# A change to a kernel

A Trainium2 kernel in Tile. Each change is traced through the code before it is run; then its result is given, and at the end why.

## The inputs

From the reference program:

~~~python
D_MODEL = 1024
BATCH = 1
SEQ = 128
DEPTH = 2
DEC_BATCH = 1
DEC_SEQ = 512
PAST_LEN = 128
GRID_W = 64
HEAD_DIM = 64
N_HEADS = D_MODEL // HEAD_DIM
N_KV_HEADS = N_HEADS // 4
NA_KH = 8
NA_KW = 16
D_FF = ((8 * D_MODEL // 3 + 127) // 128) * 128
CONV_W = 3
Q_BLOCK = 128
ROPE_BASE = 10000.0
EPS = 1e-6
N_MIXERS = 2
kernel_name = 'hybrid_na_gqa_diffusion_step'
_drawn_inputs = setup_inputs
def setup_inputs(seed: int = 0) -> dict:
    key = jax.random.key(seed)
    ks = jax.random.split(key, 24)
    n_a = (DEPTH + N_MIXERS - 1) // N_MIXERS
    n_b = DEPTH // N_MIXERS
    f32 = jnp.float32
    D = D_MODEL
    def nrm(k, shape, scale):
        return jax.random.normal(k, shape, f32) * scale
    def gain(k, shape):
        return 1.0 + 0.1 * jax.random.normal(k, shape, f32)
    return {
        'x_prompt': nrm(ks[0], (BATCH, SEQ, D), 1.0),
        'x_sample': nrm(ks[1], (DEC_BATCH, DEC_SEQ, D), 1.0),
        'cache_na_k': nrm(ks[2], (DEC_BATCH, n_a, PAST_LEN, N_HEADS, HEAD_DIM), 1.0),
        'cache_na_v': nrm(ks[3], (DEC_BATCH, n_a, PAST_LEN, N_HEADS, HEAD_DIM), 1.0),
        'cache_gqa_k': nrm(ks[4], (DEC_BATCH, n_b, PAST_LEN, N_KV_HEADS, HEAD_DIM), 1.0),
        'cache_gqa_v': nrm(ks[5], (DEC_BATCH, n_b, PAST_LEN, N_KV_HEADS, HEAD_DIM), 1.0),
        'c': nrm(ks[6], (DEC_BATCH, D), 1.0),
        'c_ctx': nrm(ks[7], (D,), 1.0),
        'ada_w': nrm(ks[8], (DEPTH, D, 6 * D), 0.5 * D ** -0.5),
        'ada_b': nrm(ks[9], (DEPTH, 6 * D), 0.02),
        'norm_mix_pre': gain(ks[10], (DEPTH, D)),
        'norm_mix_post': gain(ks[11], (DEPTH, D)),
        'norm_ffn_pre': gain(ks[12], (DEPTH, D)),
        'norm_ffn_post': gain(ks[13], (DEPTH, D)),
        'na_w_qkv': nrm(ks[14], (n_a, D, 3 * N_HEADS * HEAD_DIM), D ** -0.5),
        'na_w_o': nrm(ks[15], (n_a, N_HEADS * HEAD_DIM, D), (N_HEADS * HEAD_DIM) ** -0.5),
        'na_rpb': nrm(ks[16], (n_a, N_HEADS, 2 * NA_KH - 1, 2 * NA_KW - 1), 0.5),
        'gqa_w_qkv': nrm(ks[17], (n_b, D, (N_HEADS + 2 * N_KV_HEADS) * HEAD_DIM), D ** -0.5),
        'gqa_w_o': nrm(ks[18], (n_b, N_HEADS * HEAD_DIM, D), (N_HEADS * HEAD_DIM) ** -0.5),
        'gqa_q_norm': gain(ks[19], (n_b, HEAD_DIM)),
        'gqa_k_norm': gain(ks[20], (n_b, HEAD_DIM)),
        'ffn_w_up': nrm(ks[21], (DEPTH, D, 2 * D_FF), D ** -0.5),
        'ffn_conv_w': nrm(ks[22], (DEPTH, CONV_W, 2 * D_FF), CONV_W ** -0.5),
        'ffn_conv_b': nrm(jax.random.fold_in(ks[22], 1), (DEPTH, 2 * D_FF), 0.02),
        'ffn_w_down': nrm(ks[23], (DEPTH, D_FF, D), D_FF ** -0.5),
    }
def setup_inputs(seed=0):
    import zlib
    import numpy as np
    out = dict(_drawn_inputs(seed))
    spreads = {}
    factors = {'gqa_q_norm': 7.793, 'ffn_conv_b': 5.625}
    for name, (base, spread) in spreads.items():
        noise = np.random.default_rng([zlib.crc32(name.encode()), seed]).standard_normal(out[name].shape)
        drawn = base * np.exp(spread * noise) if base else spread * noise
        out[name] = __import__('jax').numpy.asarray(drawn.astype(out[name].dtype))
    for name, factor in factors.items():
        out[name] = (out[name] * factor).astype(out[name].dtype)
    return out
~~~

## The kernel

This version passes the check below. Parts that the changes do not touch are left out, as marked.

~~~python
from collections import deque
from contextlib import ExitStack
from itertools import chain
import numpy as np
import concourse.bass as bass
import concourse.tile as tile
from concourse import mybir
from concourse._compat import with_exitstack
F32 = mybir.dt.float32
F32R = mybir.dt.float32r
BF16 = mybir.dt.bfloat16
AF = mybir.ActivationFunctionType
# ... lines 13 to 16 left out
P = 128
D = 1024
KC = D // P
NS = 512
NP = 128
T = NS + NP
# ... lines 23 to 25 left out
KVH = 4
# ... lines 27 to 37 left out
NPK = 6
NAR = 2
OW = {0: 0, 2: 1, 4: 2}
OEARLY = 2
TH = 322
PLAIN = 2
NC = 3
QKH = (slice(0, 256), slice(256, T))
CTX = 2
ORDER0 = "f f f t0 s0 f s1 t1 f f t2 f a f f s2 s3 f f f f f".split()
ORDER = (
    "f f t0 s0 f s1 t1 f f t2 f a f f s2 s3 f f f f f f".split(),
    "p0 f f t0 s0 f s1 t1 f t2 p1 f f f v a p2 s2 s3 f f f".split(),
)
ORDER2 = (
    "t0 s0 s1 f f f t1 f f t2 f s2 f s3 f f f f f f f".split(),
# ... lines 54 to 60 stand in the diff
PU0 = 6
LAST = {(10, 6): 1, (8, 6): 3, (5, 6): 3, (1, 6): 3, (1, 5): 1}
HALF = (slice(0, 512), slice(512, D))
DLEAD = 3
DPRE = (8, 10, 12, 14)
KP = (2, 2, 2, 2, 1)
GORDER = ("s0 p v s1 t0".split(), "s0 l1 l2 t0 s1 t1 t2".split())
def raw_ap(ap, offset, dims):
    return bass.AP(tensor=ap.tensor, offset=ap.offset + offset, ap=[list(d) for d in dims])
class Banks:
    def __init__(self):
        self.free, self.held, self.first = deque(), {}, None
    def add(self, pool, n):
        self.free.extend((pool, i) for i in range(n))
        self.last = pool
    def drop(self, n):
# ... lines 77 to 79 left out
    def get(self, name):
        b = next((f for f in self.free if f[0] is self.first), self.free[0])
        self.free.remove(b)
        t = b[0].tile([P, 512], F32, tag=f"b{b[1]}", name=name, bufs=1)
        self.held[id(t)] = (b, t)
        return t
    def put(self, t):
        self.free.append(self.held.pop(id(t))[0])
@with_exitstack
def hybrid_step(ctx: ExitStack, tc: tile.TileContext, A, O):
# ... lines 90 to 96 left out
    def mm(*a, **k):
        pe(nc.tensor.matmul(*a, **k))
    def turn(*a, **k):
        pe(nc.tensor.transpose(*a, **k))
    def f32(t):
        return t.bitcast(F32)
    def pool(name, bufs=1, side="left", **k):
        return tc.tile_pool(name=name, bufs=bufs, side=side, reuse_waits="tile", **k)
    cst = ctx.enter_context(pool("cst"))
    wp = ctx.enter_context(pool("wp", 4))
    sm = ctx.enter_context(pool("sm", 4))
    dr = ctx.enter_context(tc.tile_pool(name="dr", bufs=1, space=DRAM))
    bk = Banks()
# ... lines 110 to 114 left out
    cc = wp.tile([40, P], F32, tag="wr", name="cc")
    def const_loads():
        nc.sync.dma_start(cc[0:8, :], A["c"].rearrange("o (k p) -> (o k) p", p=P))
        nc.sync.dma_start(cc[8:16, :], A["c_ctx"].rearrange("(k p) -> k p", p=P))
        nc.sync.dma_start(cc[16:32, :], A["ada_b"][0, 0:2048].rearrange("(k p) -> k p", p=P))
        nc.sync.dma_start(cc[32:40, :], A["norm_mix_pre"][0].rearrange("(k p) -> k p", p=P))
        nc.sync.dma_start(ident, A["k_ident"])
    mhalf = cst.tile([P, 1], F32, name="mhalf")
    nc.gpsimd.memset(mhalf, -0.5)
    scolp = cst.tile([P, 2 * KC + 30], F32, name="scolp")
    nc.gpsimd.memset(scolp, 0.0)
    zero_f = scolp[:, 2 * KC : 2 * KC + 8]
    cws = [cst.tile([P, 4, 2 * FC], F32, name=f"cw{l}") for l in range(2)]
    nc.scalar.activation(cws[0][:, 0, 0:1], mhalf, AF.Silu)
    modrow = [
        [dr.tile([2, D], F32, name=f"modrow_{l}_{i}") for i in range(6)] for l in range(2)
    ]
    xres = [[dr.tile([P, D], F32, name=f"xres_{s}_{t}") for t in range(NT)] for s in range(3)]
    def x_in(t):
        return A["x_sample"][0, t * P : (t + 1) * P, :] if t < 4 else A["x_prompt"][0]
    def wsplit(src, a, b, low=None, own=None, pin=False, after=None):
        q = own or wp
        raw = wp.tile([P, a, b], F32, tag="wr", name="wr")
        nc.sync.dma_start(raw, src)
        hi = q.tile([P, a, b], F32R, tag="wh", name="wh")
        i = nc.scalar.copy(hi, raw)
        lo = q.tile([P, a, b], F32R, tag="wl", name="wl")
        j = (low or nc.vector).tensor_sub(lo, raw, f32(hi))
# ... lines 143 to 151 left out
    def passes(acc, st, w, first, last):
        for n, (x, y) in enumerate(((st[0], w[0]), (st[0], w[1]), (st[1], w[0]))):
            mm(acc, x, y, start=first and n == 0, stop=last and n == 2)
# ... lines 155 to 162 left out
    def new_hT(hpool):
        return [hpool.tile([P, KC, GAP], F32R, name=f"hT{i}") for i in range(2)]
    class Halves:
        EDGE = (0, 190, TH)
        def __init__(self, keep, tmp):
            self.B = {n: [keep.tile([P, 4, TH], F32R, name=f"B{n}{i}") for i in range(2)] for n in ("11", "21")}
            self.h = tmp.tile([P, KC, 2 * TH], F32, name="hF")
# ... lines 170 to 173 left out
        def put(self, q, tv, col0):
            dst = self.h[:, 4 * q : 4 * q + 4, col0 : col0 + P]
            w = max(0, min(P, TH - col0))
            if w:
                hi, lo = (x[:, :, col0 : col0 + w] for x in self.B[("11", "21")[q]])
                nc.scalar.copy(hi, tv[:, :, 0:w])
            nc.scalar.copy(dst, tv)
            def rest():
                if w:
                    nc.vector.tensor_sub(lo, tv[:, :, 0:w], f32(hi))
            return rest
# ... lines 185 to 187 left out
        def parts(self, n, src, c0=0, c1=TH):
            hi, lo = (x[:, :, c0:c1] for x in self.B[n])
            nc.scalar.copy(hi, src)
# ... lines 191 to 208 left out
    def ada_work(p, rawp, group, steps, todo, wait=1, sizes=()):
# ... lines 210 to 215 left out
        loads = deque((l, idx, k) for l, idx in todo for k in range(KC))
        raws = deque()
        def load():
            if loads:
                l, idx, k = loads.popleft()
                raw = rawp.tile([P, D], F32, tag="wr", name="wr")
                nc.sync.dma_start(raw, A["ada_w"][l, k * P : k * P + P, idx * D : idx * D + D])
                raws.append((l, idx, k, raw))
# ... lines 224 to 228 left out
        while raws:
            n = min(len(raws), next(sizes, len(raws)))
            for _ in range(n):
                l, idx, k, raw = raws.popleft()
                if k == 0:
                    for q in range(2):
                        nc.sync.dma_start(bias[q::32, :], quarters(A["ada_b"][l, idx * D : idx * D + D]))
                        if idx in gain_of:
                            nc.sync.dma_start(gr[q::32, :], quarters(A[gain_of[idx]][l]))
                    ps = bk.get("ada")
                for j in range(4):
                    mm(ps[32 * j : 32 * j + 32, 0:256], scolp[:, 2 * k : 2 * k + 32], raw[:, 256 * j : 256 * j + 256],
                       start=k == 0, stop=k == KC - 1)
                if k < KC - 1:
                    continue
                orow = p.tile([P, 256], F32, tag="arow", name="arow")
                nc.vector.tensor_add(orow, ps[:, 0:256], bias)
                bk.put(ps)
                if idx in gain_of:
                    nc.vector.scalar_tensor_tensor(
                        orow, orow, 1.0 if idx in (1, 4) else 0.0, gr, op0=ALU.add, op1=ALU.mult
                    )
                for q in range(2):
                    nc.scalar.dma_start(quarters(modrow[l][idx][q]), orow[q::32, :])
# ... lines 253 to 259 left out
    class Finish:
# ... lines 261 to 268 left out
        def mod_tile(self, l, i, cond):
            t = self.mp.tile([P, D], F32, tag="mod", name="mod")
            nc.sync.dma_start(t, modrow[l][i][cond].partition_broadcast(P))
            return t
        def ahead(self, t):
# ... lines 274 to 279 left out
            xo = self.np.tile([P, D], F32, tag="xo", name="xo")
            nc.sync.dma_start(xo, self.xold(t))
            self.xo[t] = xo
        def stat(self, y, first=None):
            junk = self.np.tile([P, 512], BF16, tag="junk", name="junk")
            ss = sm.tile([P, 1], F32, name="sso", bufs=12)
            self.stat_ins = nc.scalar.activation(junk, y, AF.Square, accum_out=ss)
            v = sm.tile([P, 1], F32, name="v0", bufs=12)
            nc.gpsimd.tensor_scalar(
                v, ss, 1.0 / D, EPS if first is None else first, op0=ALU.mult, op1=ALU.add
# ... lines 290 to 295 left out
        def sums(self, t, y0, y1, v0):
            if t not in self.xo:
                self.ahead(t)
            xm = self.xmp.tile([P, D], F32, tag="xm", name="xm")
# ... lines 300 to 303 left out
            bk.put(y0)
            bk.put(y1)
# ... lines 306 to 338 left out
        def turns(self, t):
# ... lines 340 to 342 left out
            for q in range(2):
                tr = bk.get("tr")
                tv = tr.rearrange("p (a b) -> p a b", a=4)
                for j in range(4):
                    turn(tv[:, j, :], xm[:, (4 * q + j) * P : (4 * q + j + 1) * P], ident)
                if isinstance(self.hT, Halves):
                    lows.append((self.hT.put(q, tv, col0), tr))
                    continue
                hs = self.hT[0][:, 4 * q : 4 * q + 4, col0 : col0 + P]
                nc.scalar.copy(hs, tv)
                lows.append((q, tr, tv, hs))
            def low():
                if isinstance(self.hT, Halves):
                    for rest, tr in lows:
                        rest()
                        bk.put(tr)
                    return
                for q, tr, tv, hs in lows:
                    nc.vector.tensor_sub(self.hT[1][:, 4 * q : 4 * q + 4, col0 : col0 + P], tv, f32(hs))
                    bk.put(tr)
            return low
        def end(self, t, y0, y1, v0):
# ... lines 365 to 368 left out
            return lambda: self.turns(t)()
    r_na = ExitStack()
    opool = r_na.enter_context(pool("o0", 1, "right"))
    of0 = [opool.tile([P, T], F32, name=f"of{p}") for p in range(KC)]
# ... lines 373 to 376 left out
    wqkv = A["na_w_qkv"][0]
    def na_v_tile():
        return vpool.tile([P, 6, 4, HD], F32, tag="vt", name="vt", bufs=2)
    def na_v_put(vt, c, src):
        nc.scalar.copy(vt[:, c], src.rearrange("p (a d) -> p a d", a=4))
    def na_v_cache(vts, g):
        vc = vpool.tile([P, 256], F32, tag="vc", name="vc", bufs=1)
        nc.scalar.dma_start(
            vc, A["cache_na_v"][0, 0][:, 4 * g : 4 * g + 4, :].rearrange("t h d -> t (h d)")
        )
        na_v_put(vts, 5, vc)
    def na_v_out(g, src):
        vo = vpool.tile([P, 256], F32, tag="vc", name="vo", bufs=1)
        nc.scalar.copy(vo, src)
# ... lines 391 to 394 left out
    with ExitStack() as s:
        sp = s.enter_context(pool("st"))
        xts = []
        def x_load(t):
            xt = sp.tile([P, D], F32, name=f"x0_{t}")
            if t < 4:
                nc.sync.dma_start(xt, raw_ap(A["x_sample"], 16 * t * D, [[D, 16], [GW * D, 8], [1, D]]))
            else:
                nc.sync.dma_start(xt, x_in(t))
            xts.append(xt)
# ... lines 405 to 408 left out
        ct = bk.get("ct")
# ... lines 410 to 414 left out
        bk.put(ct)
        for q in range(2):
            nc.vector.tensor_copy(scolp[:, q : 2 * KC : 2], scol[:, 8 * q : 8 * q + 8])
        xT = sp.tile([P, KC, T], F32, name="xT")
        gcol = sp.tile([P, KC, 2], F32, name="gcol")
        hcol = sp.tile([P, KC, 2], F32, name="hcol")
        def x_norm(t):
            xt = xts[t]
            ss = sm.tile([P, 1], F32, name="ss")
            junk = sp.tile([P, D], BF16, tag="junk", name="junk0")
            nc.scalar.activation(junk, xt, AF.Square, accum_out=ss)
            r = rstd_of(ss, D)
            nc.vector.tensor_scalar(xt, xt, r, None, op0=ALU.mult)
        def x_turn(t):
            for q in range(2):
                tr = bk.get("tr")
                tv = tr.rearrange("p (a b) -> p a b", a=4)
                for j in range(4):
                    turn(tv[:, j, :], xts[t][:, (4 * q + j) * P : (4 * q + j + 1) * P], ident)
                dst = xT[:, 4 * q : 4 * q + 4, t * P : t * P + P]
                if q:
                    nc.vector.tensor_copy(dst, tv)
                else:
                    nc.scalar.copy(dst, tv)
                bk.put(tr)
        def mod_load(i):
            out = {}
            for n in range(2):
                for h in range(2):
                    out[n, h] = sp.tile([P, 4, 256], F32, tag="wf", name="wf", bufs=7)
                    nc.sync.dma_start(out[n, h], rows(A["ada_w"][0], 4 * h, 4, D - D * n + 256 * i, 256))
            return out
        def mod_rows(i, ws):
            row = bk.get("row")
            for (n, h), w in ws.items():
                for j in range(4):
                    k = 4 * h + j
                    mm(row[32 * j : 32 * j + 32, 256 * n : 256 * n + 256], scolp[:, 2 * k : 2 * k + 32],
                       w[:, j, :], start=h == 0, stop=h == 1)
            rs = sp.tile([P, 512], F32, tag="rs", name="rs")
            nc.scalar.copy(rs, row)
            bk.put(row)
            return rs
        def mod_cols(i, rs):
            col = bk.get("col")
            for n in range(4):
                mm(col[:, 2 * n : 2 * n + 2], rs[:, n * P : n * P + P], sel, start=True, stop=True)
            cv = col[:, 0:8].rearrange("p (a b) -> p a b", b=2)
# ... lines 463 to 465 left out
            nc.vector.scalar_tensor_tensor(gcol[:, ks, :], cv[:, 0:2, :], 1.0, bc(8), op0=ALU.add, op1=ALU.add)
            nc.vector.tensor_mul(gcol[:, ks, :], gcol[:, ks, :], bc(16))
            nc.vector.tensor_add(hcol[:, ks, :], cv[:, 2:4, :], bc(0))
            bk.put(col)
# ... lines 470 to 493 left out
        vb = [bk.get("vp") for _ in range(NT)]
        def v_part(k, cs):
            for c in cs:
                wh, wl = wv[k // 4]
                passes(vb[c][:, 0:256], tuple(x[:, k, c * P : c * P + P] for x in hT),
                       (wh[:, k % 4, :], wl[:, k % 4, :]), k == 0, k == KC - 1)
# ... lines 500 to 519 left out
        for l in range(2):
            cr = sp.tile([2 * FC, 4, P], F32, tag="wf", name="cr", bufs=7)
            nc.scalar.dma_start(cr[:, 0:3, :], A["ffn_conv_w"][l].rearrange("j (n p) -> n j p", p=P))
            nc.scalar.dma_start(cr[:, 3, :], A["ffn_conv_b"][l].rearrange("(n p) -> n p", p=P))
            crs.append(cr)
        for l in range(2):
            cp = bk.get("cp")
# ... lines 527 to 530 left out
            bk.put(cp)
        v_part(6, range(NT))
        for c in range(NT):
# ... lines 534 to 537 left out
            bk.put(vb[c])
    def prompt_scores(ap, sides):
        nm = sm.tile([P, 4], F32, name="nmp")
        su = sm.tile([P, 4], F32, name="sup")
        pp = ap.tile([P, 4, P], F32, tag="pp", name="pp", bufs=1)
        for b in range(2):
            sp = bk.get("sp")
            for j in range(2):
                q, kh, kl = sides[2 * j + b]
                sv = sp[:, j * P : j * P + P]
                mm(sv, q, kh, start=True, stop=False)
                mm(sv, q, kl, start=False, stop=True)
# ... lines 550 to 555 left out
            bk.put(sp)
# ... lines 557 to 560 left out
    def prompt_turn(ap, pp, tag, nb):
        tp = bk.get("tp")
        for i in range(4):
            turn(tp[:, i * P : i * P + P], pp[:, i, :], ident)
        x = ap.tile([P, 512], F32, tag=tag, name="ptp", bufs=nb)
        nc.scalar.copy(x, tp)
        bk.put(tp)
        return x.rearrange("p (a b) -> p a b", a=4)
    class First:
        def __init__(self, l):
            self.raws, self.ws = {}, {}
            for i in range(2):
                raw = self.raws[0, i] = wp.tile([P, KC, P], F32, tag="wr", name="wr")
                nc.sync.dma_start(raw, rows(A["ffn_w_up"][l], 0, 8, i * FC * P, P))
        def split(self, i):
            raw = self.raws[0, i]
            hi, lo = self.ws[0, i] = [wp.tile([P, KC, P], F32R, tag=x, name=x) for x in ("wh", "wl")]
            nc.scalar.copy(hi, raw)
            return nc.vector.tensor_sub(lo, raw, f32(hi))
    def behind(ins, other):
        tc.add_manual_dep(ins.ins, other.ins.name, no_sync, reason="order")
    class Mix:
# ... lines 583 to 587 left out
        def part0(self, t, p):
            if t not in self.y0:
                self.y0[t] = bk.get("y0")
            wh, wl = self.ws[0, p // 2]
            passes(self.y0[t], self.st(p, t), (wh[:, p % 2, :], wl[:, p % 2, :]), p == 0, p == KC - 1)
        def second(self, fin, first):
# ... lines 594 to 596 left out
            for t in range(NT):
                v0.append(fin.stat(self.y0[t]))
            for t in range(NT):
                y1 = bk.get("y1")
                for p in range(KC):
                    wh, wl = self.ws[1, p // 2]
                    passes(y1, self.st(p, t), (wh[:, p % 2, :], wl[:, p % 2, :]), p == 0, p == KC - 1)
# ... lines 604 to 620 left out
    with l_na:
# ... lines 622 to 632 left out
        def na_v_items(g):
# ... lines 634 to 638 left out
            def part(c, k0, k1):
# ... lines 640 to 655 left out
        def na_qk_items(p):
# ... lines 657 to 666 left out
            def k_put(c0, c1, src):
                for b in range(2):
                    own, oth = own_oth(b)
                    nc.scalar.copy(d["kh"][b][own, c0:c1], src[own])
                    nc.scalar.copy(d["kh"][b][oth, c0:c1], src[own])
                    nc.vector.tensor_sub(d["kl"][b][own, c0:c1], src[own], f32(d["kh"][b][own, c0:c1]))
            def part(which, half, k0):
# ... lines 674 to 685 left out
                if which == 0:
# ... lines 687 to 691 left out
                    for qc, pc in pieces:
                        for b in range(2):
                            own, oth = own_oth(b)
# ... lines 695 to 700 left out
                else:
                    if half == 0:
                        d["kh"] = [ap.tile([P, T + P], F32R, tag=f"kh{b}", name=f"kh{b}") for b in range(2)]
# ... lines 704 to 708 left out
                    if half == 1:
                        d["kp"] = ap.tile([P, P], F32, tag="kc", name="kp", bufs=2)
# ... lines 711 to 745 left out
        class Head:
# ... lines 747 to 760 left out
            def scores(self, slot):
                b, nm, su, rc = self.b, self.nm, self.su, self.rc
                qs, kh, kl = qk_of[self.h // 2]
                sp = bk.get("s")
                lq = qs[b][:, slot * P : slot * P + P]
                s3 = sp[:, 0:384].rearrange("p (a b) -> p a b", b=P)
                mm(s3, lq, keys(kh[b], slot), start=True, stop=False)
                mm(s3, lq, keys(kl[b], slot), start=False, stop=True)
                pt = ap.tile([P, 384], F32, tag="p", name="p", bufs=NPT)
                self.pts.append(pt)
                nc.vector.tensor_tensor_reduce(
                    s3, s3, self.tb[:, self.TABLE[slot], :],
                    1.0, BIG, ALU.add, ALU.min, nm[:, slot : slot + 1],
                )
                nc.scalar.activation(pt, sp[:, 0:384], AF.Exp, bias=nm[:, slot : slot + 1],
                                     scale=-1.0, accum_out=su[:, slot : slot + 1])
                bk.put(sp)
                nc.vector.reciprocal(rc[:, slot : slot + 1], su[:, slot : slot + 1])
                nc.gpsimd.tensor_scalar(pt, pt, rc[:, slot : slot + 1], 1.0, op0=ALU.mult, op1=ALU.mult)
            def turns(self, i):
                tp = bk.get("tp")
                for a, c in enumerate(self.BANKS[i]):
                    for j, (slot, part) in enumerate(self.SRC[c]):
                        n = self.BLOCK[slot][part]
                        turn(tp[:, (2 * a + j) * P : (2 * a + j + 1) * P],
                             self.pts[slot][:, n * P : n * P + P], ident)
                x = self.t[i] = ap.tile([P, 512], F32, tag="pk", name="pk", bufs=NPK)
                if i:
                    nc.vector.tensor_copy(x, tp)
                else:
                    nc.scalar.copy(x, tp)
                bk.put(tp)
        def values(two):
            po = bk.get("po")
            vt = vts_of[two[0].h // 4]
            def block(ov, c, x):
                for v in two:
                    rows_ = slice(64 * v.b, 64 * v.b + 64)
                    mm(ov[rows_], vt[:, c, v.h % 4, :], x(v), start=c == 5, stop=c == 3)
            block(po, 5, lambda v: v.t[0])
            for i in (1, 2):
                for a, c in enumerate(Head.BANKS[i]):
# ... lines 803 to 805 left out
            for c0, c1, q0 in ((8, 56, 128), (56, 64, 0), (0, 8, 64)):
                nc.scalar.copy(om[:, :, c0:c1].rearrange("p r c -> p c r"),
                               po[:, q0 : q0 + 8 * (c1 - c0)].rearrange("p (c r) -> p c r", r=8))
            bk.put(po)
        osp0 = []
        m0 = Mix(0, A["na_w_o"][0], lambda p, t: tuple(x[:, t * P : t * P + P] for x in osp0[p]))
        def o_split(p):
            hi, lo = osp0[p]
            nc.scalar.copy(hi, of0[p])
# ... lines 815 to 822 left out
        for g in range(1, 4):
            put_qk(2 * g)
            items.append(na_v_items(g))
            put_qk(2 * g + 1)
        def stream():
            items[0][0]()
            tail = None
            for n, (load, parts) in enumerate(items):
                for i, part in enumerate(parts):
                    part()
# ... lines 833 to 840 left out
                tail = marks.get(n + 1, tail)
# ... lines 842 to 845 left out
        ada0 = ada_work(
            l_ada.enter_context(pool("ada")), l_ada.enter_context(pool("adar", NAR)), NAR, 1, ((0, 2), (0, 4), (0, 3))
# ... lines 848 to 854 left out
        for slot in range(4):
            head.scores(slot)
            fill(slot < 3)
        for h in range(H):
# ... lines 859 to 862 left out
            for i, step in enumerate(order):
# ... lines 864 to 868 left out
                elif step[0] == "s" and nxt:
                    nxt.scores(int(step[1]))
                elif step[0] == "t":
                    head.turns(int(step[1]))
                elif step == "v":
                    values((before, head))
                if pr and step == "p0":
                    sides = []
                    for hh in range(4 * g, 4 * g + 4):
                        qs, kh, kl = qk_of[hh // 2]
                        b = hh % 2
                        sides.append((qs[b][:, QW - P :], kh[b][:, T:], kl[b][:, T:]))
# ... lines 881 to 883 left out
                if pr and step == "p2":
                    po = bk.get("po")
                    for j in range(2):
                        for b in range(2):
                            mm(po[64 * b : 64 * b + 64, j * P : j * P + P], vts_of[g][:, 4, 2 * j + b, :],
                               pth[:, 2 * j + b, :], start=True, stop=True)
                    for j in range(2):
                        nc.scalar.copy(of0[2 * g + j][:, NS:T], po[:, j * P : j * P + P])
                    bk.put(po)
            before = head
            head = nxt
            if h == 11:
                def early(ps, *rows_):
                    for ts in rows_:
                        for p in ps:
# ... lines 899 to 908 left out
            if h == 12:
# ... lines 910 to 912 left out
                osp0.extend([hpool.tile([P, T], F32R, name=f"o{i}{p}") for i in "hl"] for p in range(OEARLY, KC))
# ... lines 914 to 938 left out
    def ffn(l, hT, hT_close, xold, xnew, nxt, todo, late, late_close, side, back, first, fin0, after=None):
# ... lines 940 to 943 left out
        w_up, w_dn = A["ffn_w_up"][l], A["ffn_w_down"][l]
        HB = ((0, 384), (384, GAP))
        def load_dn(k, c0, c1, own=None):
            pin = tc.keep_in_program_order if k < 4 and c0 == 0 else lambda i: i
            w2 = wsplit(rows(w_dn, k, 1, 0, D), 1, D, nc.gpsimd if k % 2 else None, own)
            p = own or dn
            ain = p.tile([P, 384], F32, tag="ain", name="ain", bufs=3)
            pin(nc.sync.dma_start(ain[:, 0 : c1 - c0], actd[k][:, c0:c1]))
            hi = p.tile([P, 384], F32R, tag="ahi", name="ahi")
            pin(nc.scalar.copy(hi[:, 0 : c1 - c0], ain[:, 0 : c1 - c0]))
# ... lines 954 to 961 left out
        with ExitStack() as s2:
            sw = s2.enter_context(pool("sw", 1, side))
            sw2 = s2.enter_context(pool("sw2", 2, side))
            ct = up = ada = None
            ws, raws, done = first.ws, first.raws, set(first.ws)
            nr = [len(raws)]
            def fetch():
                while nr[0] < len(need) and (nr[0] < 4 or need[nr[0] - 4] in done):
                    p, i = need[nr[0]]
                    raw = wp.tile([P, KC, P], F32, tag="wr", name="wr")
                    nc.sync.dma_start(raw, rows(w_up, 0, 8, (p + i * FC) * P, P))
                    raws[p, i] = raw
                    nr[0] += 1
            def pair_of(own, tags, n):
                return [own.tile([P, n, P], F32R, tag=x, name=x) for x in tags]
            def split(src, hl, low):
                nc.scalar.copy(hl[0], src)
                low.tensor_sub(hl[1], src, f32(hl[0]))
            def plain(p, i, low):
                ws[p, i] = pair_of(wp, ("wh", "wl"), KC)
# ... lines 982 to 984 left out
            def value(p, low):
                ws["w", p] = pair_of(sw, ("vh", "vl"), KC)
# ... lines 987 to 997 left out
            def sum_parts(i, p, low):
                ws[i, p] = pair_of(wp, ("wh", "wl"), KC)
# ... lines 1000 to 1003 left out
            def block_product(u, w, h, b, first, last=True, lows=False):
# ... lines 1005 to 1007 left out
                for i, (k, n) in enumerate(seq):
                    mm(u, w[n == 1][:, 4 * h + k, :], hT.B[b][n == 2][:, k, :], start=first and i == 0,
                       stop=last and i == 11, skip_group_check=True)
            def product(m, p):
# ... lines 1012 to 1014 left out
                if first:
                    banks[key] = bk.get("u" + key[0])
# ... lines 1017 to 1019 left out
            def copied(name, p, u):
                small[name, p] = sw2.tile([P, TH], F32, tag=name, name=name)
                return nc.scalar.copy(small[name, p], u)
            def sums(p):
                if p not in cs:
                    c = cs[p] = sw.tile([P, 4 * TH + 3], F32, tag="C", name="C", bufs=NC)
# ... lines 1026 to 1030 left out
            def conv(part, p):
                c, n = sums(p), p + part * FC
                t = ct.tile([P, 2, 512], F32, tag="t", name="t", bufs=1)[:, :, 0:TH]
                def taps(d):
                    c0 = 1 + (2 * TH + 1) * part + d
# ... lines 1036 to 1044 left out
            def conv_gate(p):
                t = conv(1, p)
                o = up.tile([P, 2, TH], F32, tag="act", name="act", bufs=3)
                nc.vector.tensor_mul(o, t, ts.pop(p))
                outs.append((p, o.rearrange("p a b -> p (a b)")[:, 0:GAP]))
                cs.pop(p)
            def evict(m, p, u):
                if m == 1:
                    copied("c1", p, u)
                elif m == 2:
                    nc.vector.tensor_add(block(p, 0, 0), u, small.pop(("c1", p)))
                    bk.put(banks.pop(("y", p)))
# ... lines 1057 to 1062 left out
                elif m == 3:
                    nc.vector.tensor_add(block(p, 0, 1), u, small.pop(("u2", p)))
                    bk.put(banks.pop(("z", p)))
                    conv_value(p)
                else:
                    nc.scalar.copy(block(p, 1, 0), u)
                    bk.put(banks.pop(("x", p)))
                    conv_gate(p)
            def store():
                while outs:
                    q, t = outs.popleft()
                    nc.sync.dma_start(actd[q], t)
            def plain0(p, i):
                x = banks["p", p, i] = bk.get("ux")
                block_product(x[:, 0:TH], ws[p, i], 0, "11", True)
                c = copied("c1", (p, i), x[:, 0:TH])
                y = bk.get("uy")
                block_product(y[:, 0:TH], ws[p, i], 1, "21", True)
                a = nc.vector.tensor_add(block(p, i, 0), y[:, 0:TH], small.pop(("c1", (p, i))))
                bk.put(y)
                return c, a
            def plain1(p, i):
# ... lines 1085 to 1087 left out
                nc.scalar.copy(block(p, i, 1), x[:, 0:TH])
                bk.put(x)
            fetch()
            bk.first = psx
            banks["x", PLAIN] = bk.get("ux")
# ... lines 1093 to 1113 left out
            for n, c in enumerate(chunks):
# ... lines 1115 to 1130 left out
            if todo:
                adap = s2.enter_context(pool("ada", 1, side))
                ada = ada_work(adap, s2.enter_context(pool("adar", 3, side)), 3, *(
# ... lines 1134 to 1138 left out
            for p in range(PLAIN, FC):
                nx = p + 1 if p + 1 < FC else None
                for m, q in ((6, p), (5, p), (1, nx), (7, p), (2, nx), (3, p), (4, p)):
# ... lines 1142 to 1144 left out
                    if m == 5:
                        if nx:
                            block_sums(nx)
                        else:
                            lds.append(load_dn(len(lds), *HB[0]))
# ... lines 1150 to 1157 left out
                    elif m == 3:
                        if not nx:
                            lds.append(load_dn(len(lds), *HB[0]))
                        elif nx + 1 < FC:
                            corner(nx + 1)
                    if ada:
                        for _ in range(1 if nxt else LAST.get((FC - p, m), 0)):
                            next(ada, None)
            if ada:
                drain(ada)
# ... lines 1168 to 1178 left out
        for grp, (c0, c1) in (((0, 1, 2), HB[0]), ((3, 4), HB[1])):
            acc = {t: [bk.get("acc") for _ in range(2)] for t in grp}
# ... lines 1181 to 1185 left out
            for k in range(FC - tail):
                if len(lds) <= k:
                    lds.append(load_dn(k, c0, c1))
# ... lines 1189 to 1194 left out
                if t == 2 and k in DPRE:
                    pre.append(load_dn(len(pre), *HB[1], dn2))
                if nxt and late and k in (3, 6):
                    late.pop(0)()
            for k in range(FC - tail, FC):
                lds.append(load_dn(k, c0, c1))
            prev, lds, pre = lds, pre, deque()
            for t in grp:
# ... lines 1203 to 1209 left out
                for i in range(tail):
# ... lines 1211 to 1213 left out
                    if t == 2:
                        lds.append(load_dn(len(lds), *HB[1]))
                    if t == 4 and after:
                        after(i)
                late.append(fin.end(t, acc[t][0], acc[t][1], fin.stat(acc[t][0])))
# ... lines 1219 to 1221 left out
    wqkv = A["gqa_w_qkv"][0]
    def gqa_w(c0, u, own=None):
        return wsplit(rows(wqkv, 2 * u, 2, c0, 512), 2, 512, None, own)
    wkv = []
    hT, hp2, late, xmp = ffn(
        0, hT, hp1.close, lambda t: xres[0][t], lambda t: xres[1][t], (1, 1, 0, NS),
        ((0, 5), (1, 1), (1, 0), (1, 2), (1, 4)), late, xmp.close, "right", "left", first, fin,
        lambda u: wkv.append(gqa_w(1024, u)),
    )
    keep = ctx.enter_context(ExitStack())
    kp = keep.enter_context(pool("gk", 1, "right"))
    qst = [[kp.tile([P, 4, T], F32R, name=f"gq{hq}{b}") for b in range(2)] for hq in range(2)]
    kh = kp.tile([P, KVH, T + P], F32R, name="gkh")
    kl = kp.tile([P, KVH, T + P], F32R, name="gkl")
    vt = kp.tile([P, 6, KVH, HD], F32, name="gvt")
    opr = kp.tile([P, KC, P], F32, name="opr")
    gqs = ExitStack()
    ap = gqs.enter_context(pool("gp", 2, "right"))
    tab = ap.tile([P, 2, 2, 4, HD], F32, name="tab", bufs=1)
    nc.scalar.dma_start(tab[:, 1], A["k_rope"])
    gn = ap.tile([P, 2, 2, HD], F32, name="gn", bufs=1)
    for i, nm in enumerate(("gqa_q_norm", "gqa_k_norm")):
        nc.scalar.dma_start(gn[:, i, 0, :], A[nm][0].partition_broadcast(P))
        for b in range(2):
            nc.scalar.dma_start(
                gn[:, i, 1, :].rearrange("p (a b c) -> p a b c", a=2, b=2)[:, :, b, :],
                raw_ap(A[nm], 16 - 16 * b, [[0, P], [32, 2], [1, 16]]),
# ... lines 1249 to 1254 left out
    def head_rms(src, n):
        sq = ap.tile([P, 8, HD], F32, tag="sq", name="sq", bufs=2)[:, 0:n, :]
# ... lines 1257 to 1272 left out
        for b in range(2):
            for a in range(2):
                nc.vector.tensor_mul(
                    s5[:, :, a, b, :], y5[:, :, a, 1 - b, :],
                    b4[:, a, b, :].unsqueeze(1).broadcast_to([P, n, 16]),
                )
    def head_norm(dst, sq, r, t, n):
        if t < 4:
            nc.gpsimd.tensor_add(dst, dst, sq)
        nc.vector.tensor_mul(dst, dst, r.unsqueeze(2).broadcast_to([P, n, HD]))
    def put_v(c, src):
        nc.scalar.copy(vt[:, c], src.rearrange("p (a d) -> p a d", a=4))
    def turn_k(src, cols):
        tp = bk.get("tk")
        for j in range(2):
            turn(tp[:, j * P : j * P + P], src[:, j * P : j * P + P], ident)
# ... lines 1289 to 1298 stand in the diff
        for j in range(4):
            turn(tp[:, j * P : j * P + P], src[:, j * P : j * P + P], ident)
        tv = tp.rearrange("p (a b) -> p a b", a=4)
        cs = slice(t * P, t * P + P)
        for b in range(2):
            own, oth = own_oth(b)
            q = qst[hq][b]
            nc.scalar.copy(q[own, :, cs], tv[own])
            nc.vector.tensor_sub(q[oth, :, cs], tv[own], f32(q[own, :, cs]))
        bk.put(tp)
    def products(t, ws, first=False, after=None):
        ps = bk.get("gp")
        seq = [(k, n) for k in range(KC) for n in range(3)]
        if first:
            seq.sort(key=lambda kn: kn[1] == 1)
        for j, (k, n) in enumerate(seq):
            x, w = ((0, 0), (0, 1), (1, 0))[n]
            mm(ps, hT[x][:, k, t * P : t * P + P], ws[k // 2][w][:, k % 2, :], start=j == 0, stop=j == 3 * KC - 1)
            if after and j % 6 == 5:
                after(j // 6)
        return ps
    def heads(x):
        return x.rearrange("p (h d) -> p h d", d=HD)
    def kv_tile(t, ws, *how):
        ps = products(t, ws, *how)
        sq, r = head_rms(heads(ps[:, 0:256]), 4)
        kt = ap.tile([P, 256], F32, tag="kt", name="kt", bufs=3)
        head_gain(heads(kt), heads(ps[:, 0:256]), sq, t, 1, 4)
        put_v(t, ps[:, 256:512])
        if t == 4:
            vo = ap.tile([P, 256], F32, tag="kt", name="gvo", bufs=3)
            nc.scalar.copy(vo, ps[:, 256:512])
            nc.scalar.dma_start(O["new_gqa_v"][0, 0].rearrange("t h d -> t (h d)"), vo)
        bk.put(ps)
        def norm():
            head_norm(heads(kt), sq, r, t, 4)
            if t == 4:
                nc.scalar.dma_start(O["new_gqa_k"][0, 0].rearrange("t h d -> t (h d)"), kt)
            return lambda: turn_k(kt, slice(t * P, t * P + P) if t < 4 else slice(T, T + P))
        return norm
    def q_tile(t, hq, ws, *how):
        ps = products(t, ws, *how)
        sq, r = head_rms(heads(ps), 8)
        if hq and t >= 3:
            qt = wp.tile([P, 512], F32, tag="wr", name="qt")
        else:
            qt = ap.tile([P, 512], F32, tag="qt", name="qt", bufs=3)
        head_gain(heads(qt), heads(ps), sq, t, 0, 8)
        bk.put(ps)
# ... lines 1348 to 1353 left out
    def gqa_prompt(g):
        d = {}
        def one():
            sides = []
            for h in range(4 * g, 4 * g + 4):
                q = q_of(h)[:, NS:T]
                sides.append((q, kh[:, g, T : T + P], kl[:, g, T : T + P]))
            d["pool"] = cur[0]
            d["pp"] = prompt_scores(d["pool"], sides)
        def two():
            d["t"] = prompt_turn(d["pool"], d["pp"], "ptp", 1)
        def three():
            po = bk.get("po")
            for b in range(2):
                mm(po[64 * b : 64 * b + 64, 0 : 2 * P], vt[:, 4, g, :], d["t"][:, b::2, :], start=True, stop=True)
            nc.scalar.copy(opr[:, 2 * g : 2 * g + 2, :], po[:, 0 : 2 * P].rearrange("p (a b) -> p a b", a=2))
            bk.put(po)
        return [one, two, three]
    sps, sps_p, ta, un = ExitStack(), [], {}, {}
    class Unit:
        def __init__(self, u):
# ... lines 1375 to 1381 stand in the diff
                self.pt = [wp.tile([P, T], F32, tag="wr", name="gp") for i in range(2)]
            self.nm = sm.tile([P, 2], F32, name="nmg")
            self.su = sm.tile([P, 2], F32, name="sug")
            self.rc = sm.tile([P, 2], F32, name="rcg")
            self.t = {}
        def scores(self, i):
            g = self.g
            q = q_of(self.h)
            sp = sps_p[0].tile([P, 2, 512], F32, tag=f"d{i}", name="s2", bufs=1)
            qc = slice((2 * self.hf + i) * P, (2 * self.hf + i) * P + P)
            for a in range(2):
                mm(sp[:, a, 0:320], q[:, qc], kh[:, g, 320 * a : 320 * a + 320], start=True, stop=False)
            for a in range(2):
                mm(sp[:, a, 0:320], q[:, qc], kl[:, g, 320 * a : 320 * a + 320], start=False, stop=True)
            sv = sp[:, :, 0:320]
            nm, su, rc = self.nm[:, i : i + 1], self.su[:, i : i + 1], self.rc[:, i : i + 1]
            nc.vector.tensor_reduce(nm, sv, axis=AX.XY, op=ALU.min)
            nc.scalar.activation(self.pt[i].rearrange("p (a b) -> p a b", a=2), sv, AF.Exp,
                                 bias=nm, scale=-1.0, accum_out=su)
            nc.vector.reciprocal(rc, su)
            nc.gpsimd.tensor_scalar(self.pt[i], self.pt[i], rc, 1.0, op0=ALU.mult, op1=ALU.mult)
        def turns(self, j):
            tp = bk.get("tp")
            cs = ((0, 1), (2, 3), (4,))[j]
            for a, c in enumerate(cs):
                for i in range(2):
                    turn(tp[:, (2 * a + i) * P : (2 * a + i + 1) * P], self.pt[i][:, c * P : c * P + P], ident)
            n = 256 * len(cs)
            x = ap.tile([P, n], F32, tag=f"pk{n}", name="pk", bufs=6 if n == 512 else 4)
            if j == 0 or j == 2 and self.b == 0:
                nc.scalar.copy(x, tp[:, 0:n])
            else:
                nc.vector.tensor_copy(x, tp[:, 0:n])
            bk.put(tp)
            for a, c in enumerate(cs):
                self.t[c] = x[:, 256 * a : 256 * a + 256]
    def values(two):
        u = two[0]
        if u.hf == 0:
            ta["po"] = bk.get("po")
        for c in range(5):
            for v in two:
                mm(ta["po"][64 * v.b : 64 * v.b + 64, 256 * u.hf : 256 * u.hf + 256],
                   vt[:, c if c < 4 else 5, u.g, :], v.t[c], start=c == 0, stop=c == 4)
        if u.hf == 1:
            p = u.p
            hi, lo = osp1[p]
            nc.scalar.copy(hi[:, 0:NS], ta["po"])
            nc.vector.tensor_sub(lo[:, 0:NS], ta["po"], f32(hi[:, 0:NS]))
            bk.put(ta["po"])
            c, src = slice(NS, T), opr[:, p, :]
            if p == KC - 1:
                nc.scalar.copy(hi[:, c], src)
                nc.vector.tensor_sub(lo[:, c], src, f32(hi[:, c]))
            else:
                i = nc.gpsimd.tensor_scalar(hi[:, c], src, 1.0, None, op0=ALU.mult)
                nc.gpsimd.tensor_sub(lo[:, c], src, f32(hi[:, c]))
                tc.add_manual_dep(i.ins, last_rms[0].ins.name, no_sync, reason="order")
    ck = ap.tile([P, 256], F32, tag="ck", name="ck", bufs=1)
    nc.scalar.dma_start(ck, A["cache_gqa_k"][0, 0].rearrange("t h d -> t (h d)"))
    cv = ap.tile([P, 256], F32, tag="cv", name="cv", bufs=1)
    nc.scalar.dma_start(cv, A["cache_gqa_v"][0, 0].rearrange("t h d -> t (h d)"))
    norms, turns = deque(), deque()
    def step(tile=None, keep=1):
        if tile:
            norms.append(tile)
        while len(norms) > (1 if tile else 0):
            turns.append(norms.popleft()())
            if tile:
                break
        while len(turns) > (keep if tile else 1):
            turns.popleft()()
    wqs = [[], []]
    def queries(i):
        def after(u):
            at = {(2, 0): 0, (2, 2): 1, (4, 0): 2, (4, 1): 3, (6, 0): 4, (7, 0): 5, (9, 0): 6, (9, 1): 7}.get((i, u))
            if at is not None:
                wqs[at // 4].append(gqa_w(512 * (at // 4), at % 4, wx if at in (0, 1, 6, 7) else None))
            if (i, u) == (14, 1):
                bk.first = None
                bk.drop(4)
                psy.close()
                sps_p.append(sps.enter_context(pool("pss", space=PSUM)))
                un[0] = Unit(0)
                for j in range(2):
                    un[0].scores(j)
        return after
    for t in range(NT):
        step(kv_tile(t, wkv, t == 0, queries(t)), KP[t])
        if t == 0:
            late[0]()
        elif t == 1:
            late[1]()
            xmp.close()
            wx_s = ExitStack()
            wx = wx_s.enter_context(pool("wx", 2))
            pp_s = ExitStack()
            cur = [pp_s.enter_context(pool("prp", 1))]
# ... lines 1480 to 1485 stand in the diff
                bk.first = psx
            step(q_tile(t, hq, wqs[hq], n == 0, queries(5 + 5 * hq + n)))
            i = 5 * hq + n
            if i in (8, 9):
                for k in range(4):
                    ada_raws.append(wp.tile([P, D], F32, tag=("wh", "wl")[k % 2], name="wa"))
                    k = len(ada_raws) - 1
                    nc.sync.dma_start(ada_raws[k], A["ada_w"][1, k * P : k * P + P, 3 * D : 4 * D])
            if n == 2:
# ... lines 1495 to 1502 stand in the diff
    gqs.close()
    l_o1 = ExitStack()
    op1 = l_o1.enter_context(pool("o1"))
    osp1 = [[op1.tile([P, T], F32R, name=f"p{i}{p}") for i in "hl"] for p in range(KC)]
# ... lines 1507 to 1533 stand in the diff
            for step in GORDER[u % 2]:
                if step == "p":
                    if extra and (u == 0 or u >= PU0):
                        extra.popleft()()
                elif step[0] == "s" and u + 2 < NU:
                    un[u + 2].scores(int(step[1]))
                elif step[0] == "t" and u < NU:
                    un[u].turns(int(step[1]))
                elif step[0] == "l" and u <= NU:
                    un[u - 1].turns(int(step[1]))
                elif step == "v" and u >= 2:
                    values((un[u - 2], un[u - 1]))
            un.pop(u - 3, None)
            if u == WU:
                for k in range(4):
# ... lines 1549 to 1583 left out
_INS = [
    "x_prompt", "x_sample", "cache_na_k", "cache_na_v", "cache_gqa_k", "cache_gqa_v", "c", "c_ctx",
    "ada_w", "ada_b", "norm_mix_pre", "norm_mix_post", "norm_ffn_pre", "norm_ffn_post",
# ... lines 1587 to 1589 left out
_OUTS = [
    ("y_prompt", (1, NP, D)),
    ("y_sample", (1, NS, D)),
# ... lines 1593 to 1597 left out
def constants():
# ... lines 1599 to 1614 left out
    for half, idx in enumerate((pos // GW, pos % GW)):
        ang = idx.astype(np.float32)[:, None] * freqs[None, :]
# ... lines 1617 to 1641 left out
~~~

## The check

Each version is built for the chip and then run in the instruction-level simulator with its race detector on. The run must end, and the outputs must be finite and agree with the reference within bounds. A version can fail by a data race, a semaphore race, a deadlock, NaN or inf, wrong values, a read of memory that it has not written, or a refusal by the build. The simulator fills memory that was never written with NaN and refuses most reads of bytes that still belong to an earlier tile. Tile gives a tile its slot at its first write; tiles of one tag take their slots in the order in which the code first writes them, while other ready work may be reordered; a deadlock over slots is found when the kernel is built. The race detector takes semaphore waits and drains, with what follows from them, as order. Queue order serves between TensorE's matmuls and transposes, except in the row-tile case below; on another engine it does not order a compute instruction's write after an earlier compute instruction's read, whatever the distance. It also counts as data races, when nothing orders them, two engines on one PSUM bank and 32-partition quadrant, reads included; two matmuls from different row tiles of one tiling mode into one bank and quadrant; and two Pool instructions in which different Q7 cores both read or both write the same 16 partitions, the cores being counted from each operand's start partition. A wait on an engine's compute instruction covers its earlier compute instructions. Most reads of SBUF or PSUM bytes last written under another tensor's name are refused, padding included.

## Change 1, to the kernel above

~~~diff
--- before.py
+++ after.py
@@ -54,7 +54,7 @@
     "p0 s0 s1 t0 f f f t1 f t2 f s2 p1 f s3 v p2 f f f f".split(),
 )
 PRO = 20
-PSTEP = (3, 5, 6, 6, 8, 9)
+PSTEP = (4, 6, 7, 7, 9)
 WU = 29
 TP = 1
 PSN = 4
@@ -1289,10 +1289,10 @@
         tv = tp[:, 0:256].rearrange("p (a b) -> p a b", a=2)
         for b in range(2):
             own, oth = own_oth(b)
-            for part in (own, oth):
-                nc.scalar.copy(kh[part, b::2, cols], tv[own])
-            for part in (own, oth):
-                nc.vector.tensor_sub(kl[part, b::2, cols], tv[own], f32(kh[own, b::2, cols]))
+            nc.scalar.copy(kh[own, b::2, cols], tv[own])
+            nc.vector.tensor_sub(kl[own, b::2, cols], tv[own], f32(kh[own, b::2, cols]))
+            for k in (kh, kl):
+                nc.sync.dma_start(f32(k[oth, b::2, cols]), f32(k[own, b::2, cols]))
         bk.put(tp)
     def turn_q(src, hq, t):
         tp = bk.get("tq")
@@ -1375,7 +1375,7 @@
             self.b, self.hf, self.p = u % 2, u // 2 % 2, u // 4
             self.h = 2 * self.p + self.b
             self.g = self.h // 4
-            if u:
+            if u > 1:
                 x = ap.tile([P, 2, T], F32, tag="gp", name="gp", bufs=4)
                 self.pt = [x[:, i, :] for i in range(2)]
             else:
@@ -1480,6 +1480,10 @@
     turns.append(lambda: turn_k(ck, slice(NS, T)))
     put_v(5, cv)
     extra, ada_raws = deque(), []
+    ada_x = ap.tile([P, 256], F32, tag="kt", name="ax", bufs=3)
+    nc.gpsimd.memset(ada_x, 0.0)
+    for q in range(2):
+        nc.sync.dma_start(ada_x[q::32, :], A["ada_b"][1, 3 * D : 4 * D].rearrange("(j c) -> j c", j=4))
     for hq in range(2):
         for n, t in enumerate(((4, 0, 1, 2, 3), (0, 1, 2, 3, 4))[hq]):
             if hq and n == PSN:
@@ -1495,8 +1499,23 @@
                 extra.extend(gqa_prompt(2 * hq) + gqa_prompt(2 * hq + 1))
             for _ in range(PSTEP.count(i)):
                 extra.popleft()()
+    def mod_row():
+        l, idx, x = 1, 3, ada_x
+        ps = bk.get("ada")
+        for k, raw in enumerate(ada_raws):
+            for j in range(4):
+                mm(ps[32 * j : 32 * j + 32, 0:256], scolp[:, 2 * k : 2 * k + 32], raw[:, 256 * j : 256 * j + 256],
+                   start=k == 0, stop=k == KC - 1)
+        nc.vector.tensor_add(x, ps[:, 0:256], x)
+        bk.put(ps)
+        for q in range(2):
+            nc.scalar.dma_start(modrow[l][idx][q].rearrange("(j c) -> j c", j=4), x[q::32, :])
+    un[1] = Unit(1)
+    for i in range(2):
+        un[1].scores(i)
     turns.append(norms.popleft()())
     extra.extendleft(reversed(turns))
+    mod_row()
     pp_s.close()
     wx_s.close()
     hp2.close()
@@ -1507,27 +1526,8 @@
     with ExitStack() as s:
         ap = s.enter_context(pool("ga", 2, "right"))
         cur = [ap]
-        def mod_row():
-            l, idx = 1, 3
-            x = ap.tile([P, 256], F32, name="ax", bufs=1)
-            nc.gpsimd.memset(x, 0.0)
-            for q in range(2):
-                nc.sync.dma_start(x[q::32, :], A["ada_b"][l, idx * D : idx * D + D].rearrange("(j c) -> j c", j=4))
-            ps = bk.get("ada")
-            for k, raw in enumerate(ada_raws):
-                for j in range(4):
-                    mm(ps[32 * j : 32 * j + 32, 0:256], scolp[:, 2 * k : 2 * k + 32], raw[:, 256 * j : 256 * j + 256],
-                       start=k == 0, stop=k == KC - 1)
-            nc.vector.tensor_add(x, ps[:, 0:256], x)
-            bk.put(ps)
-            for q in range(2):
-                nc.scalar.dma_start(modrow[l][idx][q].rearrange("(j c) -> j c", j=4), x[q::32, :])
         m1 = Mix(1, A["gqa_w_o"][0], lambda p, t: tuple(x[:, t * P : t * P + P] for x in osp1[p]))
         NU = 2 * H
-        un[1] = Unit(1)
-        for i in range(2):
-            un[1].scores(i)
-        mod_row()
         for u in range(NU + 2):
             if u + 2 < NU:
                 un[u + 2] = Unit(u + 2)
~~~

### Trace

1. Hunks in order.
 - `PSTEP` goes from six entries `(3, 5, 6, 6, 8, 9)` to five, `(4, 6, 7, 7, 9)`.
 - `turn_k`: the `oth` halves of `kh` and `kl` are now filled by SBUF-to-SBUF DMAs instead of ScalarE and VectorE writes.
 - `Unit`: `if u > 1`, so unit 1's `pt` moves from one tile of tag `gp` to two tiles of `wp` tag `wr`.
 - `ada_x`: a tile of tag `kt` (bufs 3) in `gp`, with memset and bias loads before the query loop.
 - `mod_row`, and `un[1]` with both its scores, move before `pp_s.close()` and `gqs.close()`; the old copies are removed.

2. `turn_k`. For b=0, `kh[own, b::2, cols]` is 64 partitions, 2 heads, 128 columns; `kl` on `own` is the PSUM value less `kh[own]`. The DMAs read `own` and write `oth`, with partitions in dim 0 and later dims inside a row. Is issuing from SP legal? The Trainium skill's DMA page says a float32r destination always casts, and casts are GpSimd-only; here `f32(...)` is on both sides, so it is a plain copy. The bytes equal those formerly written: `kh` rounded, `kl` rounded. Scores read `kh[:, g, ...]` over all partitions under the same tensor, so Tile places the wait on the DMA. Values are closed by the equality of the bytes.

3. `ada_x`. The memset precedes both DMA loads of `x[q::32, :]`, under the same name. `mod_row` adds `ps[:, 0:256]` to it and stores rows 0,32,64,96 and 1,33,65,97. The eight `ada_raws` are created at i=8 and i=9, four each, in `wh` and `wl`, four slots per tag; k runs 0..7 with `start=k == 0`. Matmuls write all 128 partitions in four column strips, so nothing unwritten is read. A `kt` slot frees when `gvo` is stored or an older `kt` is turned, and those turns come through `step` during the queries without needing `ada_x`. No objection.

4. `PSTEP`. `extra` gains six items at i=2 (one, two, three for g=0, then g=1) and six at i=7. New pops: i=4 one(0), i=6 two(0), i=7 three(0) and one(1), i=9 two(1). That is five, so three(1) stays. It reads `d["t"]`, a `ptp` tile of pool `prp`, and that pool is closed by `pp_s.close()`. With the two pending query turns placed in front, three(1) is popped third: u=0, u=6, u=8 (`u == 0 or u >= PU0`, and only even units have `p`). So a tile is read in the code after its pool closed; the old six pops ended with three(1) inside the loop. What the builder does with such a read is not printed: a release that waits on all accessors, or reused bytes. This remains a second suspicion.

5. `wr` slots. `wp = pool("wp", 4)` and no `wr` tile printed passes its own `bufs`, so there are four slots. Which tiles are alive when unit 1 first writes `pt`?
 - hq=1 visits t in 0,1,2,3,4; `if hq and t >= 3` puts `qt` for t=3 and t=4 in `wr`.
 - During the products of the last tile, `queries(14)(1)` makes Unit(0) with two `wr` tiles.
 First writes in code order: qt3, u0p0, u0p1, qt4, then u1p0, u1p1. Six tiles for four slots.

6. When do the first four leave? After `step(q_tile(...))` for n=4: `norms` receives tile 4; tile 3 is normalised and its turn appended; with keep=1 the older turn runs. Left over: `turns` = [turn of qt3], `norms` = [qt4]. Neither has been turned. The new code next runs `un[1].scores(0)` and `(1)`; only afterwards come `turns.append(norms.popleft()())` and `extra.extendleft(reversed(turns))`. So qt3's last reader is the `p` at u=0, and qt4's is the `p` at u=6. Unit 0's `pt` tiles are read by `t0` at u=0 and by `l1 l2` at u=1. All four are live in the code at unit 1's exps. The old unit 1 took a `gp` slot and needed none of these.

7. Can those readers still go ahead of the waiting exp? They are PE instructions. `scores(0)` of unit 1 puts its matmuls in `d0` (bufs=1) and its exp writes u1p0, which waits for a `wr` slot. `d0` is released only after that exp. In the loop at u=0, `GORDER[0]` is `s0 p v s1 t0`: `s0` writes `d0` for unit 2 before `p` turns qt3.
 Chain: unit 2 matmul on `d0` waits on unit 1 exp; the exp waits on the release of qt3 (first to leave); qt3 waits on its transposes at `p`; these stand behind unit 2's matmul on TensorE.
 If TensorE keeps the program's order the cycle is closed.

8. Is that order kept? Every `mm` and `turn` is wrapped in `pe(...)`, whose definition is in the left-out lines 90 to 96. The printed `pin = tc.keep_in_program_order` used on single instructions shows the facility exists, and a wrapper taking only the instruction fits that form, though the body is not seen. Were PE free to reorder, qt3's transposes would be ready once its norm is done, and the slot could be freed early, so the cycle rests on this wrapper.

9. The second half of the cycle: u1p1 needs a second slot. Candidates are qt4 (u=6), u0p0 or u0p1 (after `l1 l2` at u=1). `s1` at u=0 writes `d1` for unit 2, and `d1` waits on unit 1's second exp, which waits on u1p1. `s1` precedes `t0`, `l1`, `l2` and the u=6 pop. Even if the first half were loosened by one turn, with qt4's still at u=6, this one holds under PE program order.

10. Other moves. Unit 1's scores read `kh` and `kl` across all 640 keys and q for tiles 0 and 1 at hq=0, all turned earlier. `un[0]` frees `d0`, `d1` by its own exps, for which slots exist. `mod_row` takes a bank and gives it back; its matmuls need no `wr` tile. The removed block took no explicit waits with it, since the code has none.

11. Weighing. The copies by DMA, `ada_x` and the moved `mod_row` hold. Six `wr` tiles compete for four slots, with each release behind a matmul that needs the blocked exp; this is found when the kernel is built, ahead of any simulated read. The late read of the closed `prp` tile at u=8 ranks second. The forecast is a deadlock over slots, uncertain only through the unseen `pe`.

Verdict before the run: it deadlocks (chance of passing: 8 in 100).

### Result

The version deadlocked.

~~~text
DeadlockException: Deadlock detected!
Tile gp_10225 (needed by I-10236, InstActivation from kernel.py::1399) is waiting for a slot of tag 'wr' of pool 'wp' (bufs=4); all of that tag's slots are held by gp_10154, gp_10155, qt_10112, qt_10197.
Tile s2_10315 (needed by I-10316, InstMatmult from kernel.py::98) is waiting for a slot of tag 'd0' of pool 'pss' (bufs=1); all of that tag's slots are held by s2_10230.
If the tiles on a line above must be live at the same time, raise bufs= for their tag or give some of them another tag.
  line 1638, in kernel: with tile.TileContext(nc) as tc:
~~~

## Trying a fix

Steps 5 to 7 found this. `gp_10154` and `gp_10155` are unit 0's tiles, `qt_10112` and `qt_10197` the pending queries. Unit 1's exp, I-10236, needs a fifth `wr` slot; unit 2's I-10316 waits on `s2_10230`, ahead of both turns. The turns must precede unit 1.

~~~diff
--- before.py
+++ after.py
@@ -1511,9 +1511,11 @@
         for q in range(2):
             nc.scalar.dma_start(modrow[l][idx][q].rearrange("(j c) -> j c", j=4), x[q::32, :])
+    turns.append(norms.popleft()())
+    while turns:
+        turns.popleft()()
+    extra.popleft()()
     un[1] = Unit(1)
     for i in range(2):
         un[1].scores(i)
-    turns.append(norms.popleft()())
-    extra.extendleft(reversed(turns))
     mod_row()
     pp_s.close()
~~~

Both query turns now precede unit 1, so its two exps take the slots they free, with at most four `wr` tiles live. The added pop runs `three` of head group 1 before `prp` closes, which removes the late read of step 4. Six items remain in `extra`; the first prompt scores move to u=0, after all their queries are turned. The main risk is a second fault in the DMA copies, which the stopped build did not test. Chance of passing: 77 in 100.

The patched version passed the check.

The pass bears out the `wr` cycle: with both query turns ahead of unit 1, the build ends. It does not prove the added pop alone, and the patched version was not run on a chip. "the first prompt scores move to u=0" holds only for head group 2; group 0's run at i=4. The patch cures the fault and keeps the change's moves, but gives up spreading the last two query turns into the unit loop. A second 9 in `PSTEP` could replace the added pop.

## Why change 1 failed

The deciding rule is that a tile takes its slot at its first write, and a slot is freed only after its holder's last access, here a read. When all slots of the tag are held and every holder's last reader stands, in its engine's order, behind an instruction that waits, directly or through others, for the new tile's writer, no order of the build can go on. Before the change, `if u:` gave unit 1 a `gp` tile of pool `ga`, so the late query turns could stay in `extra`.

On a chip. The build stops while the instructions are being ordered, so no program exists and nothing reaches a chip.

The trace in hindsight. Steps 5 to 7 decided it. Step 8 rested on the left-out body of `pe`; the deadlock agrees with program order on the PE. The second half in step 9, on `d1` and unit 1's second tile, follows from the code but is not named in the message. Step 4's late read of the `prp` tile was never tested, because the failing build stopped first; its count holds (five pops, so the prompt item falls to u=8). The patched version lacks that read, since it pops the item before `pp_s.close()`.

To carry over. When a tile is added to a tag, by a move or otherwise, count every tile of that tag still awaiting its last reader. If they fill its slots, check that at least one of those readers can run without waiting, directly or through its engine's order, for the new tile's writer.
